# A change to a kernel

A Trainium2 kernel in Tile. Each change is traced through the code before it is run; then its result is given, and at the end why.

## The inputs

From the reference program:

~~~python
D_MODEL = 1024
BATCH = 1
SEQ = 256
DEPTH = 1
CHUNK = 64
RET_HEADS = 4
RET_HEAD_DIM = D_MODEL // 8
RET_WIDTH = RET_HEADS * RET_HEAD_DIM
POOL_WINDOWS = (2, 4, 8, 16)
POOL_GROUPS = len(POOL_WINDOWS)
POOL_GROUP_DIM = D_MODEL // 8
POOL_WIDTH = POOL_GROUPS * POOL_GROUP_DIM
MIX_WIDTH = RET_WIDTH + POOL_WIDTH
IN_WIDTH = 4 * RET_WIDTH + POOL_WIDTH
D_FF = ((8 * D_MODEL // 3 + 127) // 128) * 128
CONV_WIDTH = 3
ROPE_BASE = 10000.0
LN_EPS = 1e-5
RMS_EPS = 1e-6
DEEPNORM_ALPHA = (2.0 * DEPTH) ** 0.25
DEEPNORM_BETA = (8.0 * DEPTH) ** -0.25
Q_BLOCK = 128
HG_HEADS = 8
HG_DK = 128
HG_DV = D_MODEL // HG_HEADS
HG_KW = HG_HEADS * HG_DK
HG_VW = HG_HEADS * HG_DV
FOX_HEADS = 8
FOX_DH = 128
FOX_W = FOX_HEADS * FOX_DH
MEM_LEN = 256
MEM_HEADS = 4
MEM_DH = D_MODEL // MEM_HEADS
D_FF_2 = 2816
N_BRANCH = 2
EPS = 1e-6
IN_SPLITS = [HG_KW, HG_KW, HG_VW, HG_VW, FOX_W, FOX_W, FOX_W, FOX_HEADS, N_BRANCH * D_MODEL]
IN_COLS = sum(IN_SPLITS)
def setup_inputs(seed=0):
    out = dict(first_inputs(seed))
    for name, value in second_inputs(seed + 1).items():
        if name != "x":
            out[name + "_2"] = value
    return out
def setup_inputs(seed=0):
    import zlib
    import numpy as np
    out = dict(_drawn_inputs(seed))
    spreads = {}
    factors = {'conv_b': 8.0, 'b_gate_2': 8.0, 'ffn2_pre_g_2': 3.106, 'ffn2_post_g_2': 4.236}
    for name, (base, spread) in spreads.items():
        noise = np.random.default_rng([zlib.crc32(name.encode()), seed]).standard_normal(out[name].shape)
        drawn = base * np.exp(spread * noise) if base else spread * noise
        out[name] = __import__('jax').numpy.asarray(drawn.astype(out[name].dtype))
    for name, factor in factors.items():
        out[name] = (out[name] * factor).astype(out[name].dtype)
    return out
~~~

## The kernel

This version passes the check below. Parts that the changes do not touch are left out, as marked.

~~~python
from contextlib import ExitStack
import concourse.bass as bass
import concourse.tile as tile
from concourse import mybir
from concourse._compat import with_exitstack
F32 = mybir.dt.float32
F32R = mybir.dt.float32r
U8 = mybir.dt.uint8
AF = mybir.ActivationFunctionType
ALU = mybir.AluOpType
MULT, ADD, SUB, MIN, MAX = ALU.mult, ALU.add, ALU.subtract, ALU.min, ALU.max
D = 1024
T = 256
KD = 8
NFF = 22
LN_EPS = 1e-5
RMS_EPS = 1e-6
ALPHA = 2.0 ** 0.25
RING = 8
RAW = 11
SLOTS = 52
COLS = [
    ("pool_scale", 4), ("ln1_g", 8), ("ln1_b", 8), ("conv_w0", 22), ("conv_w1", 22), ("conv_w2", 22),
    ("conv_b", 22), ("ln2_g", 8), ("ln2_b", 8), ("f1_pre", 8), ("f1_post", 8), ("mix_pre", 8),
    ("lb0", 8), ("lb1", 8), ("hg_g", 8), ("b_gate", 16), ("mix_post", 8), ("mem_pre", 8),
    ("mem_kv", 8), ("mem_post", 8), ("f2_pre", 8), ("f2_post", 8), ("fox_b", 1),
]
ROWS = ["ln1_g", "ln1_b", "ln2_g", "ln2_b", "f1_post", "mix_post", "mem_post", "f2_post"]
COL = {}
_n = 0
for _name, _w in COLS:
    COL[_name] = _n
    _n += _w
NCOL = _n
TAB = [("fmask", 256), ("ident", 128), ("sel", 8)]
TAB1 = [("ropeC", 256), ("ropeS", 256), ("dt", 1024), ("win", 1536)]
TOFF = {}
_n = 0
for _name, _w in TAB:
    TOFF[_name] = (_n, _w)
    _n += _w
NTAB = _n
for _name, _w in TAB1:
    TOFF[_name] = (_n, _w)
    _n += _w
NTAB1 = _n
LEVELS = (0, 1, 2, 4, 8, 16)
MOFF = [0, 128, 192, 256, 320, 384, 448]
FILL1, FILL2, FILL3, FILL4 = ["k"] * 4, ["k"] * 4, ["v"] * 2, ["v"] * 2
FILLS1, FILLS2, FILLS3, FILLS4 = (12, 4, 4, 4), (12, 4, 4, 4), (18, 4, 4, 4), (18, 4, 4, 4)
def make_plan():
    plan = []
    cnt = {}
    def add(name, n=1):
        for _ in range(n):
            plan.append((name, cnt.setdefault(name, 0)))
            cnt[name] += 1
    def fill(kinds):
        for k in kinds:
            add("mk") if k == "k" else add("mv", 2)
    add("p", 4)
    add("v", 4)
    for _ in range(4):
        add("q"), add("k")
    add("g", 4)
    add("wo1", 8)
    fill(FILL1)
    for _ in range(NFF):
        add("gate0"), add("val0")
    add("down0", NFF)
    fill(FILL2)
    for _ in range(NFF):
        add("gate1"), add("up1")
    add("down1", NFF)
    fill(FILL3)
    add("ia", 8)
    for _ in range(8):
        add("fa"), add("qa")
    for g in range(2):
        add("vb", 4)
        for _ in range(4):
            add("kb"), add("qb")
    add("gt", 8)
    add("brb", 8)
    add("gt", 8)
    add("ga", 8)
    add("bra", 8)
    add("wo2", 8)
    fill(FILL4)
    add("mq", 8)
    add("mo", 8)
    for _ in range(NFF):
        add("gate2"), add("up2")
    add("down2", NFF)
    return plan
PLAN = make_plan()
NP = len(PLAN)
class Stream:
    def __init__(self, nc, w, raw_p, ring_p):
        self.nc, self.w, self.raw_p, self.ring_p = nc, w, raw_p, ring_p
        self.raw = {}
        self.parts = {}
        self.n_dma = self.n_hi = self.n_split = self.n_take = self.n_done = 0
    def _dma(self):
        t = self.raw_p.tile([128, 1024], F32, tag="w", name="raw")
        self.nc.sync.dma_start(out=t, in_=self.w[self.n_dma])
        self.raw[self.n_dma] = t
        self.n_dma += 1
    def _hi(self):
        if self.n_hi == self.n_dma:
            self.prefetch()
        hi = self.ring_p.tile([128, 1024], F32R, tag="hi", name="whi")
        self.nc.scalar.copy(out=hi, in_=self.raw[self.n_hi])
        self.parts[self.n_hi] = hi
        self.n_hi += 1
    def _lo(self):
        i = self.n_split
        if self.n_hi <= i:
            self._hi()
        lo = self.raw_p.tile([128, 1024], F32R, tag="w", name="wlo")
        self.nc.vector.tensor_sub(out=lo, in0=self.raw.pop(i), in1=self.parts[i])
        self.parts[i] = (self.parts[i], lo)
        self.n_split += 1
        self.prefetch()
    def prefetch(self):
        while self.n_dma < min(NP, self.n_done + RAW - 1):
            self._dma()
    def take(self, name):
        i = self.n_take
        assert PLAN[i][0] == name, (i, PLAN[i], name)
        while self.n_split <= i:
            self._lo()
        self.n_take += 1
        return self.parts[i]
    def done(self, n=1):
        for _ in range(n):
            del self.parts[self.n_done]
            self.n_done += 1
    def pump(self, lag=1, most=None):
        if most is None:
            most = 1 if self.n_hi - self.n_take >= RING - 2 else 2
        while most and self.n_hi < min(NP, self.n_done - lag + RING):
            self._hi()
            most -= 1
        self.flush(1)
    def flush(self, keep=0):
        while self.n_split < self.n_hi - keep:
            self._lo()
@with_exitstack
def tile_model(ctx: ExitStack, tc: tile.TileContext, w, xT, xt, memT, memt, cols, rows, tabs, masks, wpool, wfb, out):
    nc = tc.nc
    PE, ACT, DVE = nc.tensor, nc.scalar, nc.vector
    const = ctx.enter_context(tc.tile_pool(name="const", bufs=1))
    raw_p = ctx.enter_context(tc.tile_pool(name="raw", bufs=RAW))
    ring_p = ctx.enter_context(tc.tile_pool(name="ring", bufs=RING))
    act_p = ctx.enter_context(tc.tile_pool(name="act", bufs=SLOTS))
    t1_p = ctx.enter_context(tc.tile_pool(name="t1", bufs=10))
    sm_p = ctx.enter_context(tc.tile_pool(name="sm", bufs=8))
    acc_p = ctx.enter_context(tc.tile_pool(name="acc", bufs=5, space=bass.MemoryType.PSUM))
    att_p = ctx.enter_context(tc.tile_pool(name="att", bufs=2, space=bass.MemoryType.PSUM))
    st_p = ctx.enter_context(tc.tile_pool(name="st", bufs=1, space=bass.MemoryType.PSUM))
    ctx.enter_context(tc.manual_schedule())
    def slot(name, dt=F32, shape=(128, 2, 256)):
        return act_p.tile(list(shape), dt, tag="u2", name=name)
    def t1(name="t1", dt=F32):
        return t1_p.tile([128, 256], dt, tag="t1", name=name)
    def small(name, n=2):
        return sm_p.tile([128, n], F32, tag="sm", name=name)
    def acc():
        return acc_p.tile([128, 512], F32, tag="acc", name="acc")
    def att():
        return att_p.tile([128, 512], F32, tag="att", name="att")
    class Act:
        def __init__(self, name, n, dt=F32, lazy=True):
            self.name, self.dt, self.t = name, dt, [None] * ((n + 1) // 2)
        def __getitem__(self, k):
            if self.t[k // 2] is None:
                self.t[k // 2] = slot(f"{self.name}{k // 2}", self.dt)
            return self.t[k // 2][:, k % 2, :]
        def pair(self, k):
            self[2 * k]
            return self.t[k]
    class HL:
        def __init__(self, name, n):
            self.h, self.l = Act(name + "h", n, F32R), Act(name + "l", n, F32R)
        def __getitem__(self, k):
            return self.h[k], self.l[k]
    c_sb = const.tile([128, NCOL], F32, name="c_sb")
    tab = const.tile([128, NTAB], F32, name="tab")
    mk_sb = const.tile([128, MOFF[-1]], U8, name="mk_sb")
# ... lines 191 to 194 left out
    wfb_sb = const.tile([128, 64], F32, name="wfb_sb")
    ones = const.tile([128, 1], F32, name="ones")
    eps = const.tile([128, 4], F32, name="eps")
    dummy = const.tile([128, 1], F32, name="dummy")
    sel = const.tile([40, 8], F32R, name="sel")
    onerow = const.tile([8, 256], F32, name="onerow")
    lb = const.tile([128, 2, 8], F32, name="lb")
    a_buf = [const.tile([128, 3, 2, 128], F32, name=f"a_buf{i}") for i in range(2)]
    def col(name, i):
        return c_sb[:, COL[name] + i:COL[name] + i + 1]
    def tb(name):
        a, n = TOFF[name]
        return tab[:, a:a + n]
    ident = tb("ident")
    EPS_LN, EPS_RMS, EPS_HALF = eps[:, 0:1], eps[:, 1:2], eps[:, 2:3]
    ws = Stream(nc, w, raw_p, ring_p)
    def mm3(out, wp, ws_, xp, start, stop):
        wh, wl = ws_(wp[0]), ws_(wp[1])
        PE.matmul(out=out, lhsT=wh, rhs=xp[0], start=start, stop=False)
        PE.matmul(out=out, lhsT=wh, rhs=xp[1], start=False, stop=False)
        PE.matmul(out=out, lhsT=wl, rhs=xp[0], start=False, stop=stop)
    def mm3i(out, xp, xs, wp, ws_, start, stop):
        xh, xl = xs(xp[0]), xs(xp[1])
        wh, wl = ws_(wp[0]), ws_(wp[1])
        PE.matmul(out=out, lhsT=xh, rhs=wh, start=start, stop=False)
        PE.matmul(out=out, lhsT=xh, rhs=wl, start=False, stop=False)
        PE.matmul(out=out, lhsT=xl, rhs=wh, start=False, stop=stop)
    def ksl(k):
        return lambda t: t[:, k * 128:(k + 1) * 128]
    def tok(a):
        return slice(a * 128, (a + 1) * 128)
    def project(name, hl, ps=None):
        wp = ws.take(name)
        ps = ps if ps is not None else acc()[:, 0:256]
        for k in range(KD):
            mm3(ps, wp, ksl(k), hl[k], k == 0, k == KD - 1)
        ws.done()
        return ps
    def project_i(name, hl, before_k=None, after=None):
        ps = [acc(), acc()]
        for p in range(4):
# ... lines 236 to 249 left out
        return ps
    def wave(names, hl, before_k=None, order=range(KD), K=KD):
        wps = [ws.take(n) for n in names]
        pss = [acc() for _ in names]
        order = list(order)
        for j, k in enumerate(order):
            if before_k:
                before_k(k)
            for wp, ps in zip(wps, pss):
                mm3(ps[:, 0:256], wp, ksl(k), hl[k], j == 0, j == K - 1)
        ws.done(len(names))
        return [ps[:, 0:256] for ps in pss]
    def project_t(name, hl, K, evac, late, order=None, before=None):
        n = K // 2
        for half in range(2):
            ps = [acc(), acc()]
            def part(p, wp, a):
                for kk in range(2):
                    k = 2 * (order[p] if order else p) + kk
                    mm3i(ps[a], hl[k], lambda t: t[:, tok(a)], wp, lambda t: t[:, kk * 512:(kk + 1) * 512],
                         p + kk == 0, 2 * p + kk == K - 1)
            m = n - late * half
            for p in range(m):
                if before and half == 0:
                    before(p)
                wp = ws.take(name)
                for a in range(2):
                    part(p, wp, a)
                ws.done()
                ws.pump()
            wps = [ws.take(name) for _ in range(m, n)]
            for a in range(2):
                for p, wp in enumerate(wps, m):
                    part(p, wp, a)
                evac(half, a, ps[a])
            ws.done(n - m)
    bg, bg2 = [], []
    def run_bg(q):
        if q:
            g = q.pop(0)
            try:
                next(g)
                q.insert(min(len(q), 1), g)
            except StopIteration:
                pass
    def tick(n=1):
        for q in (bg, bg2):
            for _ in range(n):
                run_bg(q)
    def step(n=1):
        ws.pump()
        tick(n)
    def drain_bg():
        while bg or bg2:
            tick()
    def tok_sum(st, c, parts):
        for a in range(2):
            for j, p in enumerate(parts):
                PE.matmul(out=st[:, c + a:c + a + 1], lhsT=p[:, tok(a)], rhs=ones, start=j == 0,
                          stop=j == len(parts) - 1)
    def bcast(out, v):
        for a in range(2):
            PE.matmul(out=out[:, tok(a)], lhsT=v[:, a:a + 1].to_broadcast([128, 128]), rhs=ident, start=True,
                      stop=True)
    def rstd_tok(st, c, scale, eps_ap, name, n=2):
        r = small(name, n)
        ACT.activation(out=r, in_=st[:, c:c + n], func=AF.Sqrt, scale=scale, bias=eps_ap)
        DVE.reciprocal(out=r, in_=r)
        return r
    class Presum:
        def __init__(self, n, name):
            self.s, self.first, self.pend, self.name = None, None, None, name
        def add(self, a):
            if self.first is None:
                self.first = a
                return
            if self.pend is not None:
                if self.s is None:
                    self.s = t1(self.name)
                    DVE.tensor_add(out=self.s, in0=self.first, in1=self.pend)
                else:
                    DVE.tensor_add(out=self.s, in0=self.s, in1=self.pend)
            self.pend = a
        def parts(self):
            return [self.s, self.pend]
    behind = []
    def catch_up():
        while behind:
            behind.pop(0)()
    def hilo(hl, k, src):
        ACT.copy(out=hl.h[k], in_=src)
        behind.append(lambda: DVE.tensor_sub(out=hl.l[k], in0=src, in1=hl.h[k]))
    def square_sum(src, to):
        junk = slot("sq", shape=(128, 512))
        ACT.activation(out=junk, in_=src, func=AF.Square, accum_out=to)
    def rstd2(ss, a, scale, eps_ap):
        r = small("rt", 1)
        DVE.tensor_add(out=r, in0=ss[:, 2 * a:2 * a + 1], in1=ss[:, 2 * a + 1:2 * a + 2])
        ACT.activation(out=r, in_=r, func=AF.Sqrt, scale=scale, bias=eps_ap)
        DVE.reciprocal(out=r, in_=r)
        return r
    def row_pair(name):
        t = [slot(f"{name}{h}", shape=(128, 512)) for h in range(2)]
        for h in range(2):
            i = ROWS.index(name)
            nc.gpsimd.dma_start(out=t[h], in_=rows[i, h * 512:(h + 1) * 512].partition_broadcast(128))
        return t
    def turn(src, j):
        ps = att()
        for kk in range(2):
            for a in range(2):
                PE.transpose(ps[:, kk * 256 + a * 128:kk * 256 + (a + 1) * 128],
                             src[a, j // 2][:, tok((2 * j + kk) % 4)], ident)
        return [ps[:, 0:256], ps[:, 256:512]]
    def turns(src, make, fills):
        for j in range(4):
            fill(fills[j])
            for kk, v in enumerate(turn(src, j)):
                make(2 * j + kk, v)
        fill_rest()
        fill_late()
        ws.pump(1, 4)
        ws.flush()
    memhl = HL("mem", 8)
    mem_k = Act("mk", 8)
    mem_v = [[slot(f"mv{g}", shape=(128, 512)) for g in range(2)] for _ in range(0)]
    mem_vt = {}
    memR = {}
    filler = {"g": None}
    lazy = []
    nmk = [0]
    nmv = [0]
    def fill_gen(kinds):
        late = None
        for i, kind in enumerate(kinds):
            ps = acc() if i % 2 else att()
            if kind == "k":
                f = nmk[0]
                nmk[0] += 1
                wp = ws.take("mk")
                for k in range(KD):
                    mm3(ps[:, 0:256], wp, ksl(k), memhl[k], k == 0, k == KD - 1)
                    if k == 4 and late:
                        late()
                    if k < KD - 1:
                        yield
                ws.done()
                def late(ps=ps, f=f):
                    ACT.copy(out=mem_k[f], in_=ps[:, 0:256])
                    lazy.append(lambda: DVE.tensor_mul(out=mem_k[f], in0=mem_k[f], in1=memR["bc"]))
            else:
                c = nmv[0]
                nmv[0] += 1
                wps = [ws.take("mv"), ws.take("mv")]
                mem_vt[c] = slot(f"mv{c}")
                for a in range(2):
                    for k in range(KD):
                        mm3i(ps[:, a * 256:(a + 1) * 256], memhl[k], lambda t: t[:, tok(a)], wps[k // 4],
                             lambda t: t[:, (k % 4) * 256:(k % 4 + 1) * 256], k == 0, k == KD - 1)
                        if a == 0 and k == 4 and late:
                            late()
                        if a == 0 or k < KD - 1:
                            yield
                ws.done(2)
                def late(ps=ps, vt=mem_vt[c]):
                    for b in range(2):
                        ACT.mul(vt[:, b, :], ps[:, b * 256:(b + 1) * 256], memR["tok"][:, b:b + 1])
            yield
        filler["late"] = late
    def fill_late():
        f = filler.pop("late", None)
        if f:
            f()
    def fill_start(kinds):
        ws.pump(1, 8)
        ws.flush()
        filler["g"] = fill_gen(kinds)
    def fill(n):
        g = filler["g"]
        while g is not None and n:
            try:
                next(g)
            except StopIteration:
                filler["g"] = g = None
            n -= 1
    def fill_rest():
        fill(10 ** 6)
    x = Act("x", 8)
    for j in range(4):
        nc.scalar.dma_start(out=x.pair(j), in_=xT[:, j * 512:(j + 1) * 512])
    X = {}
    ws.prefetch()
    nc.gpsimd.dma_start(out=c_sb, in_=cols)
# ... lines 443 to 457 left out
    def preload(func):
        ACT.activation(out=dummy, in_=ones, func=func)
    warm = const.tile([128, 512], F32R, name="warm")
    DVE.memset(warm.bitcast(F32), 0.0)
    wps = att()
    for _ in range(14):
        PE.matmul(out=wps, lhsT=warm[:, 0:128], rhs=warm, start=True, stop=True)
    hl = HL("x0", 8)
    def x_parts(k):
        if k % 2 == 0:
            j = k // 2
            ACT.copy(out=hl.h.pair(j), in_=x.pair(j))
            DVE.tensor_sub(out=hl.l.pair(j), in0=x.pair(j), in1=hl.h.pair(j))
    def after_p():
        ws.pump()
# ... lines 473 to 487 left out
    def rope(ps, out):
        sw = slot("sw")
        for p0, p1 in ((0, 64), (64, 0)):
            ACT.copy(out=sw[p0:p0 + 64], in_=ps[p1:p1 + 64])
        cs, sn = (rope_sb[:, i:i + 1, :].to_broadcast([128, 2, 256]) for i in range(2))
        DVE.tensor_mul(out=out, in0=ps, in1=cs)
        DVE.tensor_mul(out=sw, in0=sw, in1=sn)
        DVE.tensor_add(out=out, in0=out, in1=sw)
    def retention(h, qk):
# ... lines 497 to 512 left out
        st = st_p.tile([128, 512], F32, tag="st", name="st")
# ... lines 514 to 516 left out
        st = st_p.tile([128, 512], F32, tag="st", name="st")
# ... lines 518 to 534 left out
    mem_ss = const.tile([128, 4], F32, name="mem_ss")
    def mem_prep():
        for k in range(8):
            g = col("mem_kv", k)
            ACT.mul(memhl.h[k], mem_in[k], g)
            if k % 2:
                j = k // 2
                ACT.activation(out=mem_tok[j], in_=mem_tok[j], func=AF.Square, accum_out=mem_ss[:, j:j + 1])
                yield
            DVE.scalar_tensor_tensor(out=memhl.l[k], in0=mem_in[k], scalar=g, in1=memhl.h[k], op0=MULT, op1=SUB)
    def mem_scale():
        r = const.tile([128, 2], F32, name="memRt")
        DVE.tensor_add(out=r, in0=mem_ss[:, 0:4:2], in1=mem_ss[:, 1:4:2])
        ACT.activation(out=r, in_=r, func=AF.Sqrt, scale=1.0 / D, bias=EPS_RMS)
        DVE.reciprocal(out=r, in_=r)
        memR["tok"] = r
    def mem_bcast():
        st = st_p.tile([128, 512], F32, tag="st", name="st")
        bcast(st[:, 0:256], memR["tok"])
        memR["bc"] = const.tile([128, 256], F32, name="memRb")
        ACT.copy(out=memR["bc"], in_=st[:, 0:256])
# ... lines 556 to 577 left out
        ps = acc()
# ... lines 579 to 597 left out
    class Ln:
        def __init__(self, name):
            self.z, self.st = {}, small("lnst", 4 * 6)
            self.rows = row_pair(name + "_g"), row_pair(name + "_b")
        def evac(self, h, a, ps):
            z = self.z[a, h] = slot("z", shape=(128, 512))
            DVE.scalar_tensor_tensor(out=z, in0=X[a, h], scalar=ALPHA, in1=ps, op0=MULT, op1=ADD)
            i = 2 * a + h
            DVE.bn_stats(out=self.st[:, 6 * i:6 * i + 6], in_=z)
            if h:
                mv, r = small("lnmv"), small("lnr")
                DVE.bn_aggr(out=mv, in_=self.st[:, 12 * a:12 * a + 12])
                ACT.activation(out=r[:, 0:1], in_=mv[:, 1:2], func=AF.Sqrt, scale=1.0, bias=EPS_LN)
                DVE.reciprocal(out=r[:, 0:1], in_=r[:, 0:1])
                DVE.scalar_tensor_tensor(out=r[:, 1:2], in0=mv[:, 0:1], scalar=-1.0, in1=r[:, 0:1], op0=MULT, op1=MULT)
                for hh in range(2):
                    z = self.z[a, hh]
                    DVE.tensor_scalar(out=z, in0=z, scalar1=r[:, 0:1], scalar2=r[:, 1:2], op0=MULT, op1=ADD)
        def to_x(self, a, h):
            DVE.tensor_mul(out=X[a, h], in0=self.z[a, h], in1=self.rows[0][h])
            DVE.tensor_add(out=X[a, h], in0=X[a, h], in1=self.rows[1][h])
    def affine_parts(hl, k, v, g, b):
        z = t1("hz")
        ACT.activation(out=z, in_=v, func=AF.Identity, scale=g, bias=b)
        ACT.copy(out=hl.h[k], in_=z)
        DVE.tensor_sub(out=hl.l[k], in0=z, in1=hl.h[k])
    preload(AF.Sqrt)
    ln = Ln("ln1")
    project_t("wo1", mixin, KD, ln.evac, 2, order=[2, 3, 0, 1])
    fill_start(FILL1)
    mem_scale()
    preload(AF.Silu)
    hl = HL("h", 8)
    turns(ln.z, lambda k, v: affine_parts(hl, k, v, col("ln1_g", k), col("ln1_b", k)), FILLS1)
    for a in range(2):
        for h in range(2):
            lazy.append(lambda a=a, h=h, ln=ln: ln.to_x(a, h))
    hid = HL("hid0", NFF)
    def conv_gate(f, pg):
        h = t1("ch")
        ACT.activation(out=h, in_=pg, func=AF.Identity, scale=col("conv_w2", f), bias=col("conv_b", f))
        catch_up()
        DVE.scalar_tensor_tensor(out=h[:, 1:256], in0=pg[:, 0:255], scalar=col("conv_w1", f), in1=h[:, 1:256],
                                 op0=MULT, op1=ADD)
        DVE.scalar_tensor_tensor(out=h[:, 2:256], in0=pg[:, 0:254], scalar=col("conv_w0", f), in1=h[:, 2:256],
                                 op0=MULT, op1=ADD)
        ACT.activation(out=h, in_=h, func=AF.Silu)
        return h
    def conv_val(f, h, pv):
        DVE.tensor_mul(out=h, in0=h, in1=pv)
        hilo(hid, f, h)
        ws.pump()
        if f == 4:
            mem_bcast()
        if f > 4 and lazy:
            lazy.pop(0)()
    pss = wave(["gate0", "val0"] * 2, hl)
    for f in range(2):
# ... lines 656 to 675 left out
    ln = Ln("ln2")
    gb = const.tile([128, 2, 8], F32, name="gb")
# ... lines 678 to 682 left out
        def __init__(self, name, scale=1.0):
            self.rows, self.f, self.scale = row_pair(name), {}, scale
            self.ss, self.sx = small("pss", 4), small("psx", 4)
        def evac(self, h, a, ps):
            f = self.f[a, h] = slot("f", shape=(128, 512))
            square_sum(ps, self.ss[:, 2 * a + h:2 * a + h + 1])
            DVE.tensor_mul(out=f, in0=ps, in1=self.rows[h])
            if h:
                r = rstd2(self.ss, a, self.scale / D, EPS_RMS if self.scale == 1.0 else EPS_HALF)
                for hh in range(2):
                    DVE.scalar_tensor_tensor(out=X[a, hh], in0=self.f[a, hh], scalar=r, in1=X[a, hh], op0=MULT, op1=ADD)
                    self.after(hh, a)
        def after(self, h, a):
            square_sum(X[a, h], self.sx[:, 2 * a + h:2 * a + h + 1])
    class PostN(Post):
        def __init__(self, name, scale=1.0):
            super().__init__(name, scale)
            self.xn = {}
        def after(self, h, a):
            super().after(h, a)
            if h:
                r = rstd2(self.sx, a, 1.0 / D, EPS_RMS)
                for hh in range(2):
                    z = self.xn[a, hh] = slot("xn", shape=(128, 512))
                    DVE.tensor_scalar_mul(out=z, in0=X[a, hh], scalar1=r)
    def scaled_parts(hl, k, v, g):
        ACT.mul(hl.h[k], v, g)
        DVE.scalar_tensor_tensor(out=hl.l[k], in0=v, scalar=g, in1=hl.h[k], op0=MULT, op1=SUB)
    def rms_row(sx):
        r = small("rr2")
        DVE.tensor_add(out=r, in0=sx[:, 0:4:2], in1=sx[:, 1:4:2])
        ACT.activation(out=r, in_=r, func=AF.Sqrt, scale=1.0 / D, bias=EPS_RMS)
        DVE.reciprocal(out=r, in_=r)
        st = st_p.tile([128, 512], F32, tag="st", name="st")
        bcast(st[:, 0:256], r)
        return st[:, 0:256]
    def to_sbuf(row):
        b = t1_p.tile([128, 256], F32, tag="rbc", name="rbc", bufs=2)
        ACT.copy(out=b, in_=row)
        return b
    def swiglu(names, hl, sums):
        hid = HL("hid", NFF)
        gate, up = names
        pss = wave([gate, up] * 2, hl)
        row = rms_row(sums())
        preload(AF.Silu)
        row = to_sbuf(row)
        def gate_evac(pg):
            catch_up()
            g = t1("sw_g")
            DVE.tensor_mul(out=g, in0=pg, in1=row)
            ACT.activation(out=g, in_=g, func=AF.Silu)
            return g
        def up_evac(f, g, pu):
            u = t1("sw_u")
            DVE.tensor_mul(out=u, in0=pu, in1=row)
            DVE.tensor_mul(out=u, in0=u, in1=g)
            hilo(hid, f, u)
            ws.pump()
            if f > 4 and lazy:
                lazy.pop(0)()
        pg = project(gate, hl)
        for f in range(2):
            g = gate_evac(pss[2 * f])
            ws.pump(1, 1)
            up_evac(f, g, pss[2 * f + 1])
        g = gate_evac(pg)
        ws.pump()
        up_evac(2, g, project(up, hl))
        for f in range(3, NFF):
            g = gate_evac(project(gate, hl))
            ws.pump()
            up_evac(f, g, project(up, hl))
        catch_up()
        return hid
    fill_start(FILL2)
    hl = HL("h", 8)
    turns(ln.z, lambda k, v: affine_parts(hl, k, v, gb[:, 0, k:k + 1], gb[:, 1, k:k + 1]), FILLS2)
    def sums():
        sx = small("sx", 4)
        for a in range(2):
            for h in range(2):
                ln.to_x(a, h)
                square_sum(X[a, h], sx[:, 2 * a + h:2 * a + h + 1])
        return sx
    hid = swiglu(("gate1", "up1"), hl, sums)
    preload(AF.Sqrt)
    post = PostN("f1_post", 4.0)
    project_t("down1", hid, NFF, post.evac, 3)
    fill_start(FILL3)
    hl = HL("h", 8)
    turns(post.xn, lambda k, v: scaled_parts(hl, k, v, col("mix_pre", k)), FILLS3)
    preload(AF.Sigmoid)
    oa = Act("oa", 8)
    oa_rms = Presum(8, "poa")
    i_sb = {}
    hg_done = []
    def hgrn(hp, qa, ka, fa):
        A = a_buf[hp % 2]
        tt = slot("tt", shape=(128, 512))
        Tm, off = fa.rearrange("p h t -> p (h t)"), 0
        iv = i_sb[hp // 2]
        def odd(v, m):
            return v.rearrange("p n (j two c) -> p n j two c", two=2, c=m)[:, :, :, 1, :]
        def level_mm(m):
            n = 64 if m else 128
            s = att()[:, 0:4 * n].rearrange("p (g c) -> p g c", c=n)
            for t in range(2):
                for h in range(2):
                    q = qa[:, h:h + 1, tok(t)]
                    PE.matmul(out=s[:, 2 * t + h, :], lhsT=ka[:, h, tok(t)], rhs=odd(q, m)[:, 0] if m else q[:, 0],
                              start=True, stop=True)
            return s
        Ad = A[:, 0:2].rearrange("p t h c -> p (t h) c")
        def merge(s, m):
            li = LEVELS.index(m)
            mk = mk_sb[:, MOFF[li]:MOFF[li + 1]].unsqueeze(1).to_broadcast([128, 4, MOFF[li + 1] - MOFF[li]])
            if m == 0:
                DVE.copy_predicated(Ad, mk, s)
            else:
                DVE.copy_predicated(odd(Ad, m), mk.rearrange("p n (j c) -> p n j c", c=m),
                                    s.rearrange("p n (j c) -> p n j c", c=m))
# ... lines 805 to 856 left out
    def mix_step(rate=0.8):
        ws.pump()
        credit["h"] += rate
        if credit["h"] >= 1.0:
            credit["h"] -= 1.0
            run_bg(bg)
        run_bg(bg2)
    wfb_h = const.tile([128, 64], F32R, name="wfb_h")
    wfb_l = const.tile([128, 64], F32R, name="wfb_l")
# ... lines 866 to 868 left out
        qa, ka, fa = slot("qa"), slot("ka"), slot("fa")
# ... lines 870 to 884 left out
    chl = const.tile([40, 256], F32R, name="chl")
# ... lines 886 to 905 left out
        vb = vb_sb[h // 4]
# ... lines 907 to 962 left out
        ps = project("gt", hl)
# ... lines 964 to 979 left out
        ps = project("gt", hl)
# ... lines 981 to 986 left out
    def u_make(h):
        catch_up()
        DVE.scalar_tensor_tensor(out=sgs[h], in0=oa[h], scalar=col("hg_g", h), in1=sgs[h], op0=MULT, op1=MULT)
        hilo(u, h, sgs[h])
# ... lines 991 to 993 left out
    for h in range(8):
        ps = project("ga", hl)
        if h == 0:
            st = st_p.tile([128, 512], F32, tag="st", name="st")
# ... lines 998 to 1010 left out
    for f in (6, 7):
        DVE.tensor_mul(out=gates[f], in0=gates[f], in1=row)
    y = HL("y", 8)
    def y_evac(f, pa):
        DVE.tensor_mul(out=gates[f], in0=pa, in1=gates[f])
        DVE.tensor_add(out=gates[f], in0=gates[f], in1=yb[f])
        catch_up()
        hilo(y, f, gates[f])
    ws.flush()
    pss = wave(["bra"] * 2, u)
    for f in range(2):
        y_evac(f, pss[f])
        ws.pump()
    for f in range(2, 8):
        y_evac(f, project("bra", u))
        ws.pump()
    catch_up()
    preload(AF.Sqrt)
    post = PostN("mix_post")
    project_t("wo2", y, KD, post.evac, 2)
    fill_start(FILL4)
    hl = HL("h", 8)
    turns(post.xn, lambda k, v: scaled_parts(hl, k, v, col("mem_pre", k)), FILLS4)
    preload(AF.Exp)
    mq = Act("mq", 8)
    mo_in = HL("moi", 8)
    att_done = []
    def mem_att(h):
        sc = att()
        for a in range(2):
            for e in range(2):
                PE.matmul(out=sc[:, a * 256:(a + 1) * 256], lhsT=mq[2 * h + e][:, tok(a)], rhs=mem_k[2 * h + e],
                          start=e == 0, stop=e == 1)
        p = slot("mp")
        mn, sm = small("mmn"), small("msm")
        DVE.tensor_reduce(out=mn, in_=sc.rearrange("p (a s) -> p a s", a=2), axis=mybir.AxisListType.X, op=MIN)
        for a in range(2):
            ACT.activation(out=p[:, a, :], in_=sc[:, a * 256:(a + 1) * 256], func=AF.Exp, scale=-1.0,
                           bias=mn[:, a:a + 1], accum_out=sm[:, a:a + 1])
        DVE.reciprocal(out=sm, in_=sm)
        for a in range(2):
            DVE.tensor_scalar_mul(out=p[:, a, :], in0=p[:, a, :], scalar1=sm[:, a:a + 1])
        yield
        pt = att()
        for s in range(2):
            for a in range(2):
                PE.transpose(pt[:, s * 256 + a * 128:s * 256 + (a + 1) * 128], p[:, a, s * 128:(s + 1) * 128], ident)
        pT = slot("mpT")
        ACT.copy(out=pT, in_=pt.rearrange("p (s t) -> p s t", s=2))
        yield
        o = att()
        for e in range(2):
            for s in range(2):
                PE.matmul(out=o[:, e * 256:(e + 1) * 256], lhsT=mem_vt[h][:, s, e * 128:(e + 1) * 128],
                          rhs=pT[:, s, :], start=s == 0, stop=s == 1)
        ov = o.rearrange("p (e t) -> p e t", e=2)
        ACT.copy(out=mo_in.h.pair(h), in_=ov)
        DVE.tensor_sub(out=mo_in.l.pair(h), in0=ov, in1=mo_in.h.pair(h))
        att_done.append(h)
    pss = wave(["mq"] * 2, hl)
    for f in range(8):
        ps = pss[f] if f < 2 else project("mq", hl)
        ACT.mul(mq[f], ps, -1.0 / 16.0)
        if f % 2:
            bg.append(mem_att(f // 2))
        ws.pump()
        if f > 1:
            tick(2)
    def mo_k(p):
        if p:
            tick(2)
        while p not in att_done:
            tick()
        if p == 3:
            preload(AF.Sqrt)
    post = Post("mem_post")
    project_t("mo", mo_in, KD, post.evac, 2, before=mo_k)
    hl = HL("h", 8)
    turns(X, lambda k, v: scaled_parts(hl, k, v, col("f2_pre", k)), [0] * 4)
    g_tok = row_pair("f2_post")
    hid = swiglu(("gate2", "up2"), hl, lambda: post.sx)
    preload(AF.Sqrt)
    ss = small("ss", 4)
    fg = {}
    def out_evac(h, a, ps):
        fg[a, h] = slot("fg", shape=(128, 512))
        square_sum(ps, ss[:, 2 * a + h:2 * a + h + 1])
        DVE.tensor_mul(out=fg[a, h], in0=ps, in1=g_tok[h])
        if h:
            r = rstd2(ss, a, 4.0 / D, EPS_HALF)
            for hh in range(2):
                DVE.scalar_tensor_tensor(out=X[a, hh], in0=fg[a, hh], scalar=r, in1=X[a, hh], op0=MULT, op1=ADD)
                (nc.sync, nc.scalar)[hh].dma_start(out=out[tok(a), hh * 512:(hh + 1) * 512], in_=X[a, hh])
    project_t("down2", hid, NFF, out_evac, 4)
def _tables():
    import numpy as np
    tabs = np.zeros((128, NTAB1), np.float32)
    def put(name, v):
        a, n = TOFF[name]
        tabs[:v.shape[0], a:a + n] = v
    dh = 128
    inv_freq = np.float32(10000.0) ** (-np.arange(0, dh, 2, dtype=np.float32) / np.float32(dh))
    ang = np.arange(T, dtype=np.float32)[:, None] * inv_freq.astype(np.float32)[None, :]
    cos, sin = np.cos(ang).T, np.sin(ang).T
    put("ropeC", np.concatenate([cos, cos], 0))
    put("ropeS", np.concatenate([-sin, sin], 0))
    j = np.arange(128)[:, None]
    i = np.arange(256)[None, :]
    dts = []
    for h in range(4):
        lg = np.log(1.0 - 2.0 ** (-5.0 - h))
        same = (j // 64) == (i // 64)
        wgt = np.where(same, np.exp(lg * np.abs(i - j)), np.where(i // 64 > j // 64, np.exp(lg * (i - j)), 0.0))
        dts.append(wgt * dh ** -0.5)
    put("dt", np.concatenate(dts, 1).astype(np.float32))
    fm = np.zeros((128, 256), np.float32)
    fm[:, 128:] = np.where(np.arange(128)[None, :] > np.arange(128)[:, None], 1e30, 0.0)
    put("fmask", fm)
    put("ident", np.eye(128, dtype=np.float32))
    win = np.zeros((128, 4, 3, 128))
    src = np.arange(T)[:, None]
    dst = np.arange(T)[None, :]
    for g, wdw in enumerate((2, 4, 8, 16)):
        m = ((src <= dst) & (src > dst - wdw)) / np.minimum(dst + 1.0, wdw) - (src == dst)
        win[:, g, 0], win[:, g, 1], win[:, g, 2] = m[:128, :128], m[:128, 128:], m[128:, 128:]
    put("win", win.reshape(128, -1).astype(np.float32))
    sel = np.zeros((40, 8), np.float32)
    for h in range(8):
        sel[h, h] = sel[32 + h, h] = 1.0
    put("sel", sel)
    s = np.arange(128)[:, None]
    t = np.arange(128)[None, :]
    masks = [s == t]
    for m in LEVELS[1:]:
        v = ((s // (2 * m)) == (t // (2 * m))) & (s // m % 2 == 0)
        masks.append(v.reshape(128, -1, 2, m)[:, :, 1].reshape(128, 64))
    return tabs, np.concatenate(masks, 1).astype(np.float32)
def _pieces(inputs):
    import numpy as np
    def ii(a):
        K, F = a.shape
        v = a.reshape(K // 128, 128, F // 128, 128).transpose(2, 0, 1, 3).reshape(-1, 8, 128, 128)
        return v.transpose(0, 2, 1, 3).reshape(-1, 128, 1024)
    def tokens(a, n):
        K, F = a.shape
        per = 1024 // n
        v = a.reshape(K // 128 // per, per, 128, F // n, n).transpose(3, 0, 2, 1, 4)
        return v.reshape(-1, 128, 1024)
    a = {k: np.asarray(v) for k, v in inputs.items()}
    w1 = a["w_in"][0]
    p = {"q": ii(w1[:, 0:512]), "k": ii(w1[:, 512:1024]), "v": tokens(w1[:, 1024:1536], 512),
         "g": ii(w1[:, 1536:2048]), "p": tokens(w1[:, 2048:2560], 512)}
    p["wo1"] = tokens(a["w_out"][0], 512).reshape(2, 4, 128, 1024)[:, [2, 3, 0, 1]].reshape(8, 128, 1024)
    ff = NFF * 128
    p["val0"], p["gate0"] = ii(a["w_up"][0][:, :ff]), ii(a["w_up"][0][:, ff:])
    p["down0"] = tokens(a["w_down"][0], 512)
    for n, s in ((1, "ffn1"), (2, "ffn2")):
        wi = a[f"{s}_w_in_2"][0]
        p[f"gate{n}"], p[f"up{n}"] = ii(wi[:, :ff]), ii(wi[:, ff:])
        p[f"down{n}"] = tokens(a[f"{s}_w_down_2"][0], 512)
    w2 = a["w_in_2"][0]
    c = 1024
    p["qa"], p["fa"], p["ia"], p["ga"] = ii(w2[:, 0:c]), ii(w2[:, c:2 * c]), tokens(w2[:, 2 * c:3 * c], 512), ii(w2[:, 3 * c:4 * c])
    p["qb"], p["kb"], p["vb"] = ii(w2[:, 4 * c:5 * c]), ii(w2[:, 5 * c:6 * c]), tokens(w2[:, 6 * c:7 * c], 512)
    p["gt"] = ii(w2[:, 7 * c + 8:])
    p["bra"], p["brb"], p["wo2"] = ii(a["w_branch_a_2"][0]), ii(a["w_branch_b_2"][0]), tokens(a["w_out_2"][0], 512)
    p["mq"], p["mo"] = ii(a["w_mq_2"][0]), tokens(a["w_mo_2"][0], 512)
    wkv = a["w_mkv_2"][0]
    p["mk"], p["mv"] = ii(wkv[:, :c]), tokens(wkv[:, c:], 256)
    out = np.empty((NP, 128, 1024), np.float32)
    for i, (name, n) in enumerate(PLAN):
        out[i] = p[name][n]
    wfb = w2[:, 7 * c:7 * c + 8].reshape(8, 128, 8).transpose(1, 0, 2).reshape(128, 64)
    return out, wfb
def kernel(**inputs):
    import numpy as np
    import concourse.bacc as _bacc
    import concourse.tile as _tile
    from concourse.bass_utils import run_bass_kernel_spmd as _run
    a = {k: np.asarray(v) for k, v in inputs.items()}
    w, wfb = _pieces(inputs)
    tabs, masks = _tables()
    def feat(t):
        return t.reshape(T, 8, 128).transpose(2, 1, 0).reshape(128, 2048)
    src = {
        "pool_scale": a["pool_scale"][0], "ln1_g": a["ln1_g"][0], "ln1_b": a["ln1_b"][0],
        "conv_w0": a["conv_w"][0, 0], "conv_w1": a["conv_w"][0, 1], "conv_w2": a["conv_w"][0, 2],
        "conv_b": a["conv_b"][0], "ln2_g": a["ln2_g"][0], "ln2_b": a["ln2_b"][0],
        "f1_pre": a["ffn1_pre_g_2"][0], "f1_post": a["ffn1_post_g_2"][0], "mix_pre": a["mix_pre_g_2"][0],
        "lb0": a["hg_lb_logits_2"][0].reshape(-1), "lb1": a["hg_lb_logits_2"][1].reshape(-1),
        "hg_g": a["hg_norm_g_2"][0], "b_gate": a["b_gate_2"][0], "mix_post": a["mix_post_g_2"][0],
        "mem_pre": a["mem_pre_g_2"][0], "mem_kv": a["mem_kv_g_2"][0], "mem_post": a["mem_post_g_2"][0],
        "f2_pre": a["ffn2_pre_g_2"][0], "f2_post": a["ffn2_post_g_2"][0],
    }
    cols = np.zeros((128, NCOL), np.float32)
    for name, n in COLS:
        if name == "fox_b":
            cols[0:8, COL[name]] = a["fox_f_bias_2"][0]
        else:
            cols[:, COL[name]:COL[name] + n] = src[name].reshape(n, 128).T
    def tokens(t):
        return t.reshape(2, 128, 2, 512).transpose(1, 0, 2, 3).reshape(128, 2048)
    arrays = {
        "in_w_dram": w, "in_x_dram": feat(a["x"][0]), "in_xt_dram": tokens(a["x"][0]),
        "in_mem_dram": feat(a["mem_2"][0]), "in_memt_dram": tokens(a["mem_2"][0]),
        "in_cols_dram": cols, "in_rows_dram": np.stack([src[n] for n in ROWS]),
        "in_tabs_dram": tabs, "in_masks_dram": masks,
        "in_wpool_dram": a["w_pool"][0].transpose(1, 0, 2).reshape(128, 512), "in_wfb_dram": wfb,
    }
    arrays = {k: np.ascontiguousarray(v) for k, v in arrays.items()}
    nc = _bacc.Bacc("TRN2", target_bir_lowering=False, num_devices=1)
    args = [nc.dram_tensor(k, v.shape, mybir.dt.from_np(v.dtype), kind="ExternalInput").ap() for k, v in arrays.items()]
    args.append(nc.dram_tensor("out_0_dram", (T, D), F32, kind="ExternalOutput").ap())
    with _tile.TileContext(nc) as tc:
        tile_model(tc, *args)
    r = _run(nc, [arrays], core_ids=[0])
    o = r.results[0]["out_0_dram"]
    return np.ascontiguousarray(o.reshape(1, T, D))
~~~

## The check

Each version is built for the chip and then run in the instruction-level simulator with its race detector on. The run must end, and the outputs must be finite and agree with the reference within bounds. A version can fail by a data race, a semaphore race, a deadlock, NaN or inf, wrong values, a read of memory that it has not written, or a refusal by the build. The simulator fills memory that was never written with NaN and refuses most reads of bytes that still belong to an earlier tile. Tile gives a tile its slot at its first write; tiles of one tag take their slots in the order in which the code first writes them, while other ready work may be reordered; a deadlock over slots is found when the kernel is built.

## Change 1, to the kernel above

~~~diff
--- before.py
+++ after.py
@@ -46,61 +46,19 @@
 NTAB1 = _n
 LEVELS = (0, 1, 2, 4, 8, 16)
 MOFF = [0, 128, 192, 256, 320, 384, 448]
-FILL1, FILL2, FILL3, FILL4 = ["k"] * 4, ["k"] * 4, ["v"] * 2, ["v"] * 2
-FILLS1, FILLS2, FILLS3, FILLS4 = (12, 4, 4, 4), (12, 4, 4, 4), (18, 4, 4, 4), (18, 4, 4, 4)
-def make_plan():
-    plan = []
-    cnt = {}
-    def add(name, n=1):
-        for _ in range(n):
-            plan.append((name, cnt.setdefault(name, 0)))
-            cnt[name] += 1
-    def fill(kinds):
-        for k in kinds:
-            add("mk") if k == "k" else add("mv", 2)
-    add("p", 4)
-    add("v", 4)
-    for _ in range(4):
-        add("q"), add("k")
-    add("g", 4)
-    add("wo1", 8)
-    fill(FILL1)
-    for _ in range(NFF):
-        add("gate0"), add("val0")
-    add("down0", NFF)
-    fill(FILL2)
-    for _ in range(NFF):
-        add("gate1"), add("up1")
-    add("down1", NFF)
-    fill(FILL3)
-    add("ia", 8)
-    for _ in range(8):
-        add("fa"), add("qa")
-    for g in range(2):
-        add("vb", 4)
-        for _ in range(4):
-            add("kb"), add("qb")
-    add("gt", 8)
-    add("brb", 8)
-    add("gt", 8)
-    add("ga", 8)
-    add("bra", 8)
-    add("wo2", 8)
-    fill(FILL4)
-    add("mq", 8)
-    add("mo", 8)
-    for _ in range(NFF):
-        add("gate2"), add("up2")
-    add("down2", NFF)
-    return plan
-PLAN = make_plan()
-NP = len(PLAN)
+FILLS = {"ln1": (3, 5, 5, 5, 0), "ln2": (3, 5, 5, 5, 0), "mix": (12, 4, 4, 4, 0), "mq": (12, 4, 4, 4, 0)}
+PIECES = {"p": 4, "v": 4, "q": 4, "k": 4, "g": 4, "wo1": 8, "mk": 8, "mv": 8, "ia": 8, "fa": 8, "qa": 8, "vb": 8,
+          "kb": 8, "qb": 8, "gt": 16, "brb": 8, "ga": 8, "bra": 8, "wo2": 8, "mq": 8, "mo": 8}
+for _i, _name in enumerate(("val", "up", "up")):
+    PIECES.update({f"gate{_i}": NFF, f"{_name}{_i}": NFF, f"down{_i}": NFF})
+NP = sum(PIECES.values())
 class Stream:
     def __init__(self, nc, w, raw_p, ring_p):
         self.nc, self.w, self.raw_p, self.ring_p = nc, w, raw_p, ring_p
         self.raw = {}
         self.parts = {}
         self.n_dma = self.n_hi = self.n_split = self.n_take = self.n_done = 0
+        self.order, self.count = [], {}
     def _dma(self):
         t = self.raw_p.tile([128, 1024], F32, tag="w", name="raw")
         self.nc.sync.dma_start(out=t, in_=self.w[self.n_dma])
@@ -127,15 +85,14 @@
             self._dma()
     def take(self, name):
         i = self.n_take
-        assert PLAN[i][0] == name, (i, PLAN[i], name)
         while self.n_split <= i:
             self._lo()
         self.n_take += 1
-        return self.parts[i]
+        n = self.count[name] = self.count.get(name, 0) + 1
+        self.order.append((name, n - 1))
+        return self.parts.pop(i)
     def done(self, n=1):
-        for _ in range(n):
-            del self.parts[self.n_done]
-            self.n_done += 1
+        self.n_done += n
     def pump(self, lag=1, most=None):
         if most is None:
             most = 1 if self.n_hi - self.n_take >= RING - 2 else 2
@@ -278,6 +235,7 @@
                 ws.done()
                 ws.pump()
             wps = [ws.take(name) for _ in range(m, n)]
+            ws.flush()
             for a in range(2):
                 for p, wp in enumerate(wps, m):
                     part(p, wp, a)
@@ -366,8 +324,7 @@
             fill(fills[j])
             for kk, v in enumerate(turn(src, j)):
                 make(2 * j + kk, v)
-        fill_rest()
-        fill_late()
+        fill(fills[4])
         ws.pump(1, 4)
         ws.flush()
     memhl = HL("mem", 8)
@@ -379,11 +336,11 @@
     lazy = []
     nmk = [0]
     nmv = [0]
-    def fill_gen(kinds):
+    def fill_gen():
         late = None
-        for i, kind in enumerate(kinds):
-            ps = acc() if i % 2 else att()
-            if kind == "k":
+        for i in range(12):
+            ps = acc()
+            if i < 8:
                 f = nmk[0]
                 nmk[0] += 1
                 wp = ws.take("mk")
@@ -401,7 +358,6 @@
                 c = nmv[0]
                 nmv[0] += 1
                 wps = [ws.take("mv"), ws.take("mv")]
-                mem_vt[c] = slot(f"mv{c}")
                 for a in range(2):
                     for k in range(KD):
                         mm3i(ps[:, a * 256:(a + 1) * 256], memhl[k], lambda t: t[:, tok(a)], wps[k // 4],
@@ -411,19 +367,15 @@
                         if a == 0 or k < KD - 1:
                             yield
                 ws.done(2)
-                def late(ps=ps, vt=mem_vt[c]):
+                def late(ps=ps, c=c):
+                    vt = mem_vt[c] = slot(f"mv{c}")
                     for b in range(2):
                         ACT.mul(vt[:, b, :], ps[:, b * 256:(b + 1) * 256], memR["tok"][:, b:b + 1])
             yield
-        filler["late"] = late
-    def fill_late():
-        f = filler.pop("late", None)
-        if f:
-            f()
-    def fill_start(kinds):
-        ws.pump(1, 8)
-        ws.flush()
-        filler["g"] = fill_gen(kinds)
+        yield
+        yield
+        late()
+    filler["g"] = fill_gen()
     def fill(n):
         g = filler["g"]
         while g is not None and n:
@@ -432,8 +384,6 @@
             except StopIteration:
                 filler["g"] = g = None
             n -= 1
-    def fill_rest():
-        fill(10 ** 6)
     x = Act("x", 8)
     for j in range(4):
         nc.scalar.dma_start(out=x.pair(j), in_=xT[:, j * 512:(j + 1) * 512])
@@ -622,13 +572,12 @@
         ACT.copy(out=hl.h[k], in_=z)
         DVE.tensor_sub(out=hl.l[k], in0=z, in1=hl.h[k])
     preload(AF.Sqrt)
+    mem_scale()
     ln = Ln("ln1")
     project_t("wo1", mixin, KD, ln.evac, 2, order=[2, 3, 0, 1])
-    fill_start(FILL1)
-    mem_scale()
+    hl = HL("h", 8)
+    turns(ln.z, lambda k, v: affine_parts(hl, k, v, col("ln1_g", k), col("ln1_b", k)), FILLS["ln1"])
     preload(AF.Silu)
-    hl = HL("h", 8)
-    turns(ln.z, lambda k, v: affine_parts(hl, k, v, col("ln1_g", k), col("ln1_b", k)), FILLS1)
     for a in range(2):
         for h in range(2):
             lazy.append(lambda a=a, h=h, ln=ln: ln.to_x(a, h))
@@ -755,9 +704,8 @@
             up_evac(f, g, project(up, hl))
         catch_up()
         return hid
-    fill_start(FILL2)
     hl = HL("h", 8)
-    turns(ln.z, lambda k, v: affine_parts(hl, k, v, gb[:, 0, k:k + 1], gb[:, 1, k:k + 1]), FILLS2)
+    turns(ln.z, lambda k, v: affine_parts(hl, k, v, gb[:, 0, k:k + 1], gb[:, 1, k:k + 1]), FILLS["ln2"])
     def sums():
         sx = small("sx", 4)
         for a in range(2):
@@ -769,9 +717,8 @@
     preload(AF.Sqrt)
     post = PostN("f1_post", 4.0)
     project_t("down1", hid, NFF, post.evac, 3)
-    fill_start(FILL3)
     hl = HL("h", 8)
-    turns(post.xn, lambda k, v: scaled_parts(hl, k, v, col("mix_pre", k)), FILLS3)
+    turns(post.xn, lambda k, v: scaled_parts(hl, k, v, col("mix_pre", k)), FILLS["mix"])
     preload(AF.Sigmoid)
     oa = Act("oa", 8)
     oa_rms = Presum(8, "poa")
@@ -1028,14 +975,17 @@
     preload(AF.Sqrt)
     post = PostN("mix_post")
     project_t("wo2", y, KD, post.evac, 2)
-    fill_start(FILL4)
     hl = HL("h", 8)
-    turns(post.xn, lambda k, v: scaled_parts(hl, k, v, col("mem_pre", k)), FILLS4)
+    turns(post.xn, lambda k, v: scaled_parts(hl, k, v, col("mem_pre", k)), FILLS["mq"])
     preload(AF.Exp)
     mq = Act("mq", 8)
     mo_in = HL("moi", 8)
     att_done = []
     def mem_att(h):
+        while nmv[0] == 0 and filler["g"]:
+            fill(1)
+        while lazy:
+            lazy.pop(0)()
         sc = att()
         for a in range(2):
             for e in range(2):
@@ -1058,6 +1008,8 @@
         pT = slot("mpT")
         ACT.copy(out=pT, in_=pt.rearrange("p (s t) -> p s t", s=2))
         yield
+        while h not in mem_vt:
+            fill(1)
         o = att()
         for e in range(2):
             for s in range(2):
@@ -1086,7 +1038,7 @@
     post = Post("mem_post")
     project_t("mo", mo_in, KD, post.evac, 2, before=mo_k)
     hl = HL("h", 8)
-    turns(X, lambda k, v: scaled_parts(hl, k, v, col("f2_pre", k)), [0] * 4)
+    turns(X, lambda k, v: scaled_parts(hl, k, v, col("f2_pre", k)), [0] * 5)
     g_tok = row_pair("f2_post")
     hid = swiglu(("gate2", "up2"), hl, lambda: post.sx)
     preload(AF.Sqrt)
@@ -1102,6 +1054,8 @@
                 DVE.scalar_tensor_tensor(out=X[a, hh], in0=fg[a, hh], scalar=r, in1=X[a, hh], op0=MULT, op1=ADD)
                 (nc.sync, nc.scalar)[hh].dma_start(out=out[tok(a), hh * 512:(hh + 1) * 512], in_=X[a, hh])
     project_t("down2", hid, NFF, out_evac, 4)
+    assert ws.count == PIECES
+    return ws.order
 def _tables():
     import numpy as np
     tabs = np.zeros((128, NTAB1), np.float32)
@@ -1145,7 +1099,7 @@
         v = ((s // (2 * m)) == (t // (2 * m))) & (s // m % 2 == 0)
         masks.append(v.reshape(128, -1, 2, m)[:, :, 1].reshape(128, 64))
     return tabs, np.concatenate(masks, 1).astype(np.float32)
-def _pieces(inputs):
+def _pieces(inputs, order):
     import numpy as np
     def ii(a):
         K, F = a.shape
@@ -1178,17 +1132,15 @@
     wkv = a["w_mkv_2"][0]
     p["mk"], p["mv"] = ii(wkv[:, :c]), tokens(wkv[:, c:], 256)
     out = np.empty((NP, 128, 1024), np.float32)
-    for i, (name, n) in enumerate(PLAN):
+    for i, (name, n) in enumerate(order):
         out[i] = p[name][n]
-    wfb = w2[:, 7 * c:7 * c + 8].reshape(8, 128, 8).transpose(1, 0, 2).reshape(128, 64)
-    return out, wfb
+    return out
 def kernel(**inputs):
     import numpy as np
     import concourse.bacc as _bacc
     import concourse.tile as _tile
     from concourse.bass_utils import run_bass_kernel_spmd as _run
     a = {k: np.asarray(v) for k, v in inputs.items()}
-    w, wfb = _pieces(inputs)
     tabs, masks = _tables()
     def feat(t):
         return t.reshape(T, 8, 128).transpose(2, 1, 0).reshape(128, 2048)
@@ -1211,18 +1163,20 @@
     def tokens(t):
         return t.reshape(2, 128, 2, 512).transpose(1, 0, 2, 3).reshape(128, 2048)
     arrays = {
-        "in_w_dram": w, "in_x_dram": feat(a["x"][0]), "in_xt_dram": tokens(a["x"][0]),
+        "in_x_dram": feat(a["x"][0]), "in_xt_dram": tokens(a["x"][0]),
         "in_mem_dram": feat(a["mem_2"][0]), "in_memt_dram": tokens(a["mem_2"][0]),
         "in_cols_dram": cols, "in_rows_dram": np.stack([src[n] for n in ROWS]),
         "in_tabs_dram": tabs, "in_masks_dram": masks,
-        "in_wpool_dram": a["w_pool"][0].transpose(1, 0, 2).reshape(128, 512), "in_wfb_dram": wfb,
+        "in_wpool_dram": a["w_pool"][0].transpose(1, 0, 2).reshape(128, 512), "in_wfb_dram": a["w_in_2"][0][:, 7 * D:7 * D + 8].reshape(8, 128, 8).transpose(1, 0, 2).reshape(128, 64),
     }
     arrays = {k: np.ascontiguousarray(v) for k, v in arrays.items()}
     nc = _bacc.Bacc("TRN2", target_bir_lowering=False, num_devices=1)
-    args = [nc.dram_tensor(k, v.shape, mybir.dt.from_np(v.dtype), kind="ExternalInput").ap() for k, v in arrays.items()]
+    args = [nc.dram_tensor("in_w_dram", (NP, 128, 1024), F32, kind="ExternalInput").ap()]
+    args += [nc.dram_tensor(k, v.shape, mybir.dt.from_np(v.dtype), kind="ExternalInput").ap() for k, v in arrays.items()]
     args.append(nc.dram_tensor("out_0_dram", (T, D), F32, kind="ExternalOutput").ap())
     with _tile.TileContext(nc) as tc:
-        tile_model(tc, *args)
+        order = tile_model(tc, *args)
+    arrays["in_w_dram"] = _pieces(inputs, order)
     r = _run(nc, [arrays], core_ids=[0])
     o = r.results[0]["out_0_dram"]
     return np.ascontiguousarray(o.reshape(1, T, D))
~~~

### Trace

1. The diff in order.
- `FILL1..4`, `make_plan` and `PLAN` go. `FILLS` (five counts per site) and `PIECES` arrive, `NP` becomes `sum(PIECES.values())`, and `Stream` gains `order` and `count`.
- `take` pops `parts` and records the order; `done` only adds to `n_done`.
- `project_t` gains `ws.flush()` before its late parts.
- `turns` drops `fill_rest` and `fill_late` and runs `fill(fills[4])`.
- `fill_gen` becomes one generator of 12 items, always on `acc()` (PSUM tag "acc", 5 bufs), with a final late call after two yields.
- `mem_vt[c]` gets its slot in `late`; `fill_start` and `fill_rest` go.
- `mem_scale` moves before `Ln("ln1")`, and `preload(AF.Silu)` moves after the turns.
- Four of the five `turns` calls use `FILLS`; `mem_att` fills and drains `lazy`.
- The model returns `ws.order`; `_pieces` uses it, and `in_w_dram` is declared before its data exists.

2. Does the DRAM weight order still match the takes? `_dma` reads `self.w[n_dma]`, and piece i is returned by the i-th `take`. `order[i]` holds that take's name and per-name index, and `_pieces` fills `out[i] = p[name][n]`. The pieces are built after tracing but before `_run`. The first argument is `in_w_dram` with shape (NP,128,1024), the position of `w` in `tile_model`. This is consistent.

3. Does `NP` match? The dict gives p, v, q, k, g 20, wo1 8, mk and mv 16, ia, fa, qa, vb, kb, qb 48, gt 16, brb, ga, bra, wo2 32, mq and mo 16, which is 156, plus 9·22 = 198, so 354. The old plan: 4+4+8+4+8 = 28, mk 8, mv 8, FFNs 198, ia, fa, qa 24, vb, kb, qb 24, gt, brb, gt, ga, bra, wo2 48, mq, mo 16, also 354. `ws.count == PIECES` can hold.

4. Does `take` popping break `_hi` or `_lo`? `_lo` reads `self.parts[i]` before piece i can be taken, because `take` runs `_lo` up to i first. After `_lo`, nothing but `take` uses the entry, and the tuple stays alive in `wp`. This closes.

5. Where does the new generator stand after the first `turns`? `FILLS["ln1"]` is (3, 5, 5, 5, 0), 18 calls. For an mk item, call 1 takes the piece and issues k=0; calls 2 to 7 issue k=1 to 6; call 8 issues k=7, runs `ws.done()`, defines `late` and yields. One item is 8 calls. Calls 1-8 are mk0 and 9-16 are mk1, with mk0's `late` run at call 13 (k=4). Call 17 starts mk2 with a new `acc()` and `ws.take("mk")`, and call 18 issues k=1. The generator then rests.

6. Which "acc" tiles are live there? mk1's tile has all its matmuls, but its only reader, `ACT.copy(out=mem_k[f], in_=ps[:, 0:256])`, sits in `late`, which fires at `k == 4` of mk2, call 21. mk2's tile has k=0 and k=1 written, with k=2 to 7 still to be issued. The old `fill_rest()` and `fill_late()` emptied both inside `turns`; here the next calls come in the "ln2" `turns`, after the whole first FFN. Two of the five "acc" slots are held.

7. What comes next? After the turns the code appends `lazy` entries, defines functions and runs `pss = wave(["gate0", "val0"] * 2, hl)`; every line between is printed and none calls `fill`. `wave` makes four `acc()` tiles and at j=0 issues `mm3` for each in turn. The first three take the three free slots, and the fourth, the second "val0", finds none.

8. Can one of the first three be freed? Its reader is `conv_gate` or `conv_val`, needing the group's last matmul at j=7. That matmul stands behind the fourth tile's j=0 matmul on PE in the order of the code, which the kernel's `tc.manual_schedule()` keeps. Nothing in the wave gets out.

9. Can a held tile be freed? mk2's last matmuls are issued in the ln2 turns, after the first FFN on PE, behind the stuck matmul. mk1's tile waits for one ACT copy, whose text position is also in the ln2 turns, behind the FFN's ACT work, which reads the wave's sums. The copy's own operands are ready, so a scheduler free to hoist it could release one slot. The kernel enters `tc.manual_schedule()`, which indicates that queue order follows the code; then the copy is behind `conv_gate`'s first `ACT.activation` on `pg`. The cycle is closed: PE on a slot, the slot on ACT, ACT on PE.

10. Does the count repeat? After "ln2" 36 calls have run: mk3 complete with `late` pending, mk4 at k=3. Again two are held, and `swiglu` calls `wave([gate, up] * 2, hl)` with four tiles, the same shortage. It also asks a further tile through `pg = project(gate, hl)`.

11. Are the weight rings also short? mk2's hi and lo stay held through the FFN. `pump` allows `n_hi < n_done - 1 + 8` and `n_done` lags by the held piece, so at most seven hi tiles are outstanding. With slots from a free pool this fits eight. `prefetch` bounds raw to `n_done + 10`, with one extra slot for the lo beside its raw, which fits 11. No cycle arises there.

12. The remaining places. `mem_scale` reads `mem_ss`, written by `mem_prep`, whose driver lies in left-out lines; the old site was only one projection later. `mem_bcast` at f == 4 sets `memR["bc"]` before `lazy` pops at f > 4. `mem_att(0)` finishes all mk items and drains `lazy` before reading `mem_k`. `while h not in mem_vt: fill(1)` ends because the generator's last `late()` sets index 3. These close.

13. Could left-out lines shift the call count? The generator exists from early on, so a hidden `fill` before ln1 would now act; that cannot be settled. On the printed lines, two held accumulators plus a four-tile wave need six of five. The ranking is one fault, met first at the gate0 wave: a slot deadlock that the build should find. Its weak link is whether mk1's copy may be hoisted. The forecast is a deadlock.

Verdict before the run: it deadlocks (chance of passing: 24 in 100).

### Result

The version deadlocked.

~~~text
DeadlockException: Deadlock detected!
Tile acc_1288 (needed by I-1298, InstMatmult from kernel.py::170) is waiting for a slot of tag 'acc' (without tag= or offset=, a tile's tag is its name) of pool 'acc' (bufs=5); all of that tag's slots are held by acc_1196, acc_1238, acc_1285, acc_1286, acc_1287.
If the tiles on a line above must be live at the same time, raise bufs= for their tag or give some of them another tag.
  line 1177, in kernel: with _tile.TileContext(nc) as tc:
~~~

## Trying a fix

Steps 5 to 9 found it: acc_1196 and acc_1238 are mk1's and mk2's accumulators, acc_1285 to acc_1287 the wave's first three, and acc_1288, needed by I-1298, the fourth. A repair can end each `turns` with no filler accumulator held, also covering step 10's recurrences.

~~~diff
--- before.py
+++ after.py
@@ -326,4 +326,7 @@
                 make(2 * j + kk, v)
         fill(fills[4])
+        while filler["open"]:
+            fill(1)
+        fill_late()
         ws.pump(1, 4)
         ws.flush()
@@ -333,11 +336,11 @@
     mem_vt = {}
     memR = {}
-    filler = {"g": None}
+    filler = {"g": None, "open": False}
     lazy = []
     nmk = [0]
     nmv = [0]
     def fill_gen():
-        late = None
         for i in range(12):
+            filler["open"] = True
             ps = acc()
             if i < 8:
@@ -347,6 +350,6 @@
                 for k in range(KD):
                     mm3(ps[:, 0:256], wp, ksl(k), memhl[k], k == 0, k == KD - 1)
-                    if k == 4 and late:
-                        late()
+                    if k == 4:
+                        fill_late()
                     if k < KD - 1:
                         yield
@@ -363,6 +366,6 @@
                         mm3i(ps[:, a * 256:(a + 1) * 256], memhl[k], lambda t: t[:, tok(a)], wps[k // 4],
                              lambda t: t[:, (k % 4) * 256:(k % 4 + 1) * 256], k == 0, k == KD - 1)
-                        if a == 0 and k == 4 and late:
-                            late()
+                        if a == 0 and k == 4:
+                            fill_late()
                         if a == 0 or k < KD - 1:
                             yield
@@ -372,8 +375,13 @@
                     for b in range(2):
                         ACT.mul(vt[:, b, :], ps[:, b * 256:(b + 1) * 256], memR["tok"][:, b:b + 1])
+            filler["late"], filler["open"] = late, False
             yield
         yield
         yield
-        late()
+        fill_late()
+    def fill_late():
+        f = filler.pop("late", None)
+        if f:
+            f()
     filler["g"] = fill_gen()
     def fill(n):
~~~

Each `turns` now closes its open item and issues its pending copy, so the waves find all five slots available. The calls end at 24, 48, 80 and 112, leaving only mv3 for `mem_att(3)`, which finishes it beside at most two `project_t` accumulators. `memhl` lives longer, though a rough count stays below 52 slots. The main risk is the earlier `mem_scale`, whose producer's driver is left out, or another fault hidden behind the first. Chance of passing: 77 in 100.

The patched version passed the check.

The run confirms that the patched version clears the deadlock; it was not run on a chip. The patch cures the fault: at each `turns` end no filler accumulator is left unfinished or unread in the code. It gives up carrying an open item, and its copy's delay, across a phase boundary; `FILLS` no longer fixes the counts alone. Step 10's site is mended too. The pass shows that the 52 slots bring no deadlock, but it does not give the count of live tiles.

## Why change 1 failed

The deciding rule, that a tile waits while all slots of its tag are held, comes from the message; the counts come from the code, as far as it is printed. Before the change `fill_rest()` and `fill_late()` at the end of `turns` issued the filler's last matmuls and its last copy, so no filler accumulator was left unfinished or unread in the code before each wave.

On a chip. The build stops while the instructions are being ordered, so no program exists and nothing reaches a chip.

The trace in hindsight. The trace's forecast was right, and steps 5 to 9 decided it. Step 12 is false in "`mem_att(0)` finishes all mk items": the printed counts give 18+18+24+24 = 84 calls before it and the mk items end at call 64, so its `while nmv[0] == 0` loop does not run. That loop alone would also leave mk7's `late` pending. Step 10's second shortage was never reached in the failing version, and the patched version removes it by closing mk5 at call 48. The result settles step 9's doubt: mk1's copy was not hoisted. Steps 12 and 13 rest partly on left-out lines.

To carry over. When a change stops draining an interleaved filler at a phase boundary, count its accumulator tiles still unfinished or unread there, and add the most tiles the next phase must hold before it can free one, before comparing with `bufs`.
